# A change to a kernel

A Trainium2 kernel in raw Bass. Each change is traced through the code before it is run; then its result is given, and at the end why.

## The inputs

From the reference program:

~~~python
D_MODEL = 1024
BATCH = 1
SEQ = 256
DEPTH = 2
HY_WIDTH = 768
HY_EMB = 33
HY_FFN = 64
HY_FAST_DECAY_PCT = 0.3
HY_SLOW_DECAY_PCT = 1.5
HY_TARGET = 1e-2
HEAD_DIM = 64
ATT_GROUPS = ((128, 1), (512, 4), (2048, 16))
HEADS_PER_GROUP = 4
N_HEADS = HEADS_PER_GROUP * len(ATT_GROUPS)
ATT_WIDTH = N_HEADS * HEAD_DIM
ATT_OUT = HEADS_PER_GROUP * HEAD_DIM
ROPE_THETA = 10000.0
N_BRANCHES = 2
IN_SPLITS = (3 * HY_WIDTH, ATT_WIDTH, ATT_WIDTH, ATT_WIDTH, D_MODEL, D_MODEL)
IN_COLS = sum(IN_SPLITS)
N_EXPERTS = 16
N_GROUPS = 4
EXPERTS_PER_GROUP = N_EXPERTS // N_GROUPS
TOP_K = 2
D_EXPERT = 512
NORM_EPS = 1e-6
MASK_VALUE = -1e30
kernel_name = "hybrid_hyena_dilated_attn_grouped_moe_encoder"
_drawn_inputs = setup_inputs
def setup_inputs(seed: int = 0) -> dict:
    key = jax.random.key(seed)
    ks = iter(jax.random.split(key, 32))
    def nrm(shape, scale):
        return jax.random.normal(next(ks), shape, jnp.float32) * scale
    D, E, F = D_MODEL, N_EXPERTS, D_EXPERT
    C3 = 3 * HY_WIDTH
    return {
        "x": nrm((BATCH, SEQ, D), 1.0),
        "c": nrm((BATCH, D), 1.0),
        "norm1_g": 1.0 + nrm((DEPTH, D), 0.02),
        "norm2_g": 1.0 + nrm((DEPTH, D), 0.02),
        "w_ada": nrm((DEPTH, D, 6 * D), D ** -0.5),
        "b_ada": nrm((DEPTH, 6 * D), 0.02),
        "w_in": nrm((DEPTH, D, IN_COLS), D ** -0.5),
        "w_sc": nrm((DEPTH, 3, C3), 3 ** -0.5),
        "b_sc": nrm((DEPTH, C3), 0.02),
        "hf_w1": nrm((DEPTH, HY_EMB, HY_FFN), HY_EMB ** -0.5),
        "hf_b1": nrm((DEPTH, HY_FFN), 0.1),
        "hf_w2": nrm((DEPTH, HY_FFN, HY_FFN), HY_FFN ** -0.5),
        "hf_b2": nrm((DEPTH, HY_FFN), 0.1),
        "hf_w3": nrm((DEPTH, HY_FFN, HY_FFN), HY_FFN ** -0.5),
        "hf_b3": nrm((DEPTH, HY_FFN), 0.1),
        "hf_w4": nrm((DEPTH, HY_FFN, 2 * HY_WIDTH), 0.01),
        "hf_freq": 1.0 + nrm((DEPTH, HY_FFN), 0.01),
        "hy_bias": nrm((DEPTH, HY_WIDTH), 0.5),
        "w_br_h": nrm((DEPTH, HY_WIDTH, D), HY_WIDTH ** -0.5),
        "w_br_a": nrm((DEPTH, ATT_OUT, D), ATT_OUT ** -0.5),
        "w_out": nrm((DEPTH, D, D), D ** -0.5),
        "router_w": nrm((D, E), D ** -0.5),
        "router_bias": nrm((E,), 0.01),
        "moe_w1": nrm((DEPTH, E, D, F), D ** -0.5),
        "moe_w3": nrm((DEPTH, E, D, F), D ** -0.5),
        "moe_w2": nrm((DEPTH, E, F, D), F ** -0.5),
        "final_g": 1.0 + nrm((D,), 0.02),
    }
def setup_inputs(seed=0):
    import zlib
    import numpy as np
    out = dict(_drawn_inputs(seed))
    spreads = {}
    factors = {'hf_freq': 8.0, 'final_g': 2.796}
    for name, (base, spread) in spreads.items():
        noise = np.random.default_rng([zlib.crc32(name.encode()), seed]).standard_normal(out[name].shape)
        drawn = base * np.exp(spread * noise) if base else spread * noise
        out[name] = __import__('jax').numpy.asarray(drawn.astype(out[name].dtype))
    for name, factor in factors.items():
        out[name] = (out[name] * factor).astype(out[name].dtype)
    return out
~~~

## The kernel

This version passes the check below. Parts that the changes do not touch are left out, as marked.

~~~python
from contextlib import ExitStack
import numpy as np
import concourse.bass as bass
from concourse import mybir
F32 = mybir.dt.float32
I32 = mybir.dt.int32
ALU = mybir.AluOpType
ACT = mybir.ActivationFunctionType
AX = mybir.AxisListType
P = 128
D = 1024
SEQ = 256
DEPTH = 2
NT = SEQ // P
ND = D // P
HY = 768
NH_CH = HY // P
NSC = 3 * NH_CH
EMB = 33
FFN = 64
HD = 64
HALF = HD // 2
GROUPS = 3
# ... lines 24 to 33 left out
EPS = 1e-6
NEG = -1e30
CAP = 64
EXTRA = SEQ // CAP - 1
PAIRS = NE // 2
W = 512
HW2 = HY // 2
# ... lines 41 to 46 stand in the diff
N_BLOCKS = N_HEAD + BPP * PAIRS
RING = 6
PER_SLOT = N_BLOCKS // RING
assert N_BLOCKS % RING == 0 and N_HEAD % RING == 0
C_ID = 0
C_CT = C_ID + P
C_ST = C_CT + NT * SEQ
C_IC = C_ST + NT * SEQ
C_IS = C_IC + NT * SEQ
C_COS = C_IS + NT * SEQ
C_SIN = C_COS + SEQ
# ... lines 58 to 62 left out
C_ALL = C_DESC + NE
# ... lines 64 to 66 left out
R_BSC = R_WSC + 3 * NSC
R_HYB = R_BSC + NSC
# ... lines 69 to 77 left out
def constants():
    f64 = np.float64
    tab = np.zeros((P, C_ALL), f64)
    tab[:, C_ID:C_ID + P] = np.eye(P)
# ... lines 82 to 88 left out
    for t in range(NT):
        rows = slice(t * P, (t + 1) * P)
        tab[:, C_CT + t * SEQ:C_CT + (t + 1) * SEQ] = cos[rows]
        tab[:, C_ST + t * SEQ:C_ST + (t + 1) * SEQ] = sin[rows]
        tab[:, C_IC + t * SEQ:C_IC + (t + 1) * SEQ] = (cos * wt).T[rows] / (2 * SEQ)
        tab[:, C_IS + t * SEQ:C_IS + (t + 1) * SEQ] = (sin * wt).T[rows] / (2 * SEQ)
# ... lines 95 to 97 left out
    tab[:, C_COS:C_COS + SEQ] = np.tile(np.cos(ang), (P // HALF, 1))
    tab[:, C_SIN:C_SIN + SEQ] = -np.tile(np.sin(ang), (P // HALF, 1))
    tab[:, C_SIN + SEQ:C_SIN + 2 * SEQ] = np.tile(np.sin(ang), (P // HALF, 1))
    for t in range(NT):
        q = t * P + np.arange(P)
        tab[:, C_MASK + t * SEQ:C_MASK + (t + 1) * SEQ] = np.where(np.abs(q[:, None] - tok[None, :]) <= RADIUS, 0, NEG)
    for n, dil in enumerate(DILATION[1:]):
        q = np.arange(P)
        c = C_MASK + (NT + n) * SEQ
        tab[:, c:c + SEQ] = np.where((q[:, None] - tok[None, :]) % dil == 0, 0, NEG)
    tab[:, C_TRI:C_TRI + P] = np.triu(np.ones((P, P)), 1)
    tab[:, C_ONE:C_ONE + P] = 1.0
    tab[:, C_IOTA:C_IOTA + CAP] = np.arange(CAP)
    tab[:, C_DESC:C_DESC + NE] = NE - np.arange(NE)
    t = np.linspace(0.0, 1.0, SEQ, dtype=f32).astype(f64)
    deltas = np.linspace(np.log(1e-2) / 1.5, np.log(1e-2) / 0.3, HY, dtype=f32).astype(f64)
# ... lines 114 to 116 left out
    decay = np.stack([dec.reshape(NT, P, HY), dec_b.reshape(NT, P, HY)]).transpose(2, 0, 1, 3)
# ... lines 118 to 121 left out
    return (tab.astype(f32), np.ascontiguousarray(decay.astype(f32)), np.ascontiguousarray(zz.T.astype(f32)))
def trunk_kernel(nc, t, out):
    with ExitStack() as ctx:
# ... lines 125 to 131 left out
        xn = sb("xn", [P, NT, D])
        hT = sb("hT", [P, ND, SEQ])
        g1b = sb("g1b", [P, D])
        g2b = sb("g2b", [P, D])
        Kr = sb("Kr", [P, 2, HY])
        Ks = sb("Ks", [P, 2, HY])
        KX = sb("KX", [P, HY])
        x0T = sb("x0T", [P, NH_CH, SEQ])
        zvT = sb("zvT", [P, NH_CH, SEQ])
# ... lines 141 to 145 left out
        hrow = sb("hrow", [4, FFN])
        vT = sb("vT", [P, R_ALL])
        bT = sb("bT", [P, 6 * ND])
        hvT = sb("hvT", [FFN, 4])
        modT = sb("modT", [P, 6 * ND])
        A1 = sb("A1", [P, ND])
        A2 = sb("A2", [P, ND])
        hw1 = sb("hw1", [EMB, FFN])
        hw2 = sb("hw2", [FFN, FFN])
        hw3 = sb("hw3", [FFN, FFN])
        ss = sb("ss", [P, NT])
        rs = sb("rs", [P, NT])
        eps = sb("eps", [P, 1])
# ... lines 159 to 162 left out
        AREA = 6656
        area = sb("area", [P, AREA])
        cut = [0]
        def region(size):
            a = area[:, cut[0]:cut[0] + size]
            cut[0] += size
# ... lines 169 to 180 stand in the diff
        vv = region(NT * HY).rearrange("p (t n) -> p t n", t=NT)
        qm = xn[:, :, :].rearrange("p t d -> p (t d)").rearrange("p (x h n) -> p x h n", x=2, h=HPG)
        sm_0 = region(2 * SEQ).rearrange("p (t n) -> p t n", t=NT)
        tmp = region(2 * SEQ)
        sm = [sm_0, tmp.rearrange("p (t n) -> p t n", t=NT)]
        acc = area[:, cut[0]:cut[0] + 2 * W].rearrange("p (b n) -> p b n", b=2)
        pT = region(2 * SEQ).rearrange("p (t n) -> p t n", t=NT)
        yat = region(NT * GW).rearrange("p (t n) -> p t n", t=NT)
        cut[0] = 0
        ztok = region(NT * HY).rearrange("p (t c) -> p t c", t=NT)
        Yr = region(2 * HY).rearrange("p (m c) -> p m c", m=2)
        Ys = region(2 * HY).rearrange("p (m c) -> p m c", m=2)
        ct = [region(HW2) for _ in range(4)]
        cut[0] = 0
        merged = region(NT * D).rearrange("p (t d) -> p t d", t=NT)
        mT = xn[:, :, :].rearrange("p t d -> p (t d)").rearrange("p (k n) -> p k n", k=ND)
        sg = region(2 * NT * W).rearrange("p (b t n) -> p b t n", b=2, t=NT)
        mtmp = region(W)
        cut[0] = 0
        yacc = region(NT * D).rearrange("p (t d) -> p t d", t=NT)
        hg = hT[:, :, 0:P]
        hg_x = hT[:, :, P:2 * P]
        sel = region(NT * P).rearrange("p (t s) -> p t s", t=NT)
        selg = region(NT * P).rearrange("p (t s) -> p t s", t=NT)
        selT = region(SEQ)
        sil = region(FE)
        act = region(FE)
        actT = region(FE).rearrange("p (f s) -> p f s", f=NF)
        yS = region(D)
        posc = region(NT * 2).rearrange("p (t j) -> p t j", t=NT)
        gatec = region(NT * 2).rearrange("p (t j) -> p t j", t=NT)
        rt_at = cut[0]
        rt = [region(NT * NE) for _ in range(13)]
# ... lines 214 to 219 left out
        Krf = Kr[:, :, :].rearrange("p m c -> p (m c)")
# ... lines 221 to 224 left out
        sel_x = KX[:, 0:NT * P].rearrange("p (t s) -> p t s", t=NT)
        selg_x = KX[:, NT * P:2 * NT * P].rearrange("p (t s) -> p t s", t=NT)
# ... lines 227 to 229 left out
        bank = [ctx.enter_context(nc.psum_tensor(f"bank{i}", [P, 512], F32)) for i in range(8)]
        ident = cst[:, C_ID:C_ID + P]
        ctab = cst[:, C_CT:C_CT + NT * SEQ].rearrange("p (t f) -> p t f", t=NT)
        stab = cst[:, C_ST:C_ST + NT * SEQ].rearrange("p (t f) -> p t f", t=NT)
# ... lines 234 to 248 left out
        s_filter = sem("s_filter")
# ... lines 250 to 254 left out
        a_chain = sem("a_chain")
# ... lines 256 to 266 left out
        v_fu = sem("v_fu")
        a_fh = sem("a_fh")
        p_kt = sem("p_kt")
        v_kt = sem("v_kt")
        p_ks = sem("p_ks")
        a_ks = sem("a_ks")
        v_kx = sem("v_kx")
        a_sq = sem("a_sq")
        v_xn = sem("v_xn")
        p_tr = sem("p_tr")
        v_hT = sem("v_hT")
        p_u = sem("p_u")
        a_u = sem("a_u")
        v_u = sem("v_u")
# ... lines 281 to 316 left out
        v_layer = sem("v_layer")
# ... lines 318 to 322 left out
        def skip(eng, signals, at, times):
            for name, k in signals.items():
                at.wait_before(eng, name)
                eng.sem_inc(at.s[name], times * k)
        def first_credit(eng, signals):
            for sems in (main, ovf):
                for name in signals:
                    eng.sem_inc(sems[name], CREDIT)
# ... lines 331 to 345 left out
        stream = [("ada", b) for b in range(N_EARLY)]
        for c in range(NSC):
            if c % 4 == 3:
                stream.append(("in", c // 4))
            if c % 2 and c // 2 < N_ADA - N_EARLY:
                stream.append(("ada", N_EARLY + c // 2))
        stream += [("in", b) for b in range(NSC // 4, IN_A)]
# ... lines 353 to 358 stand in the diff
        block = ctx.enter_context(nc.Block())
        @block.sync
        def _(sp):
            sp.sem_inc(slots_free, RING)
            sp.wait_ge(s_start, 16 * N_START)
            sp.wait_ge(s_small, 16 * N_SMALL)
            with sp.Fori(0, DEPTH) as L:
                def load(n, dst, src):
                    sp.wait_ge(slots_free, L * N_BLOCKS + (n + 1))
                    sp.dma_start(dst, src).then_inc(slot_in[n % RING], 16)
                for n, (kind, b) in enumerate(stream):
                    if n == N_EARLY:
                        sp.wait_ge(s_filter, (L + 1) * 32)
                        sp.sem_inc(s_settled, 1)
# ... lines 373 to 378 left out
                    else:
                        src = {"ada": t["w_ada"], "in": t["w_in"], "out": t["w_out"]}[kind]
                        load(n, ring[n % RING][:, :].rearrange("p (k f) -> p k f", f=W),
                             src[L, :, b * W:(b + 1) * W].rearrange("(k p) f -> p k f", p=P))
# ... lines 383 to 391 left out
        def _(pool):
            with pool.Fori(0, DEPTH) as L:
# ... lines 394 to 410 left out
                for dst, src in loads:
                    pool.dma_start(dst, src).then_inc(s_small, 16)
                pool.wait_ge(v_layer, L + 1)
                settle(pool)
                pool.dma_start(decay, t["decay"]).then_inc(s_filter, 16)
                pool.dma_start(hw4, t["hf_w4"][L, :, :]).then_inc(s_filter, 16)
# ... lines 417 to 424 stand in the diff
                pool.wait_ge(p_br, (L + 1) * 8)
            pool.wait_ge(s_out, 16 * NT)
        @block.tensor
        def _(pe):
            def mm(dst, lhsT, rhs, start, stop):
                return pe.matmul(dst, lhsT, rhs, start=start, stop=stop, skip_group_check=True)
# ... lines 431 to 434 left out
            def free_after(done, value, n=1):
                pe.wait_ge(done, value)
                pe.sem_inc(slots_free, n)
            with pe.Fori(0, DEPTH) as L:
# ... lines 439 to 444 left out
                pe.wait_ge(v_layer, L + 1)
                pe.transpose(bank[6][:, 0:R_ALL], vrow[0:R_ALL, :], ident[0:R_ALL, 0:R_ALL])
                pe.transpose(bank[6][:, P:P + 6 * ND], brow[:, :], ident[0:6 * ND, 0:6 * ND])
                pe.transpose(bank[6][0:FFN, 2 * P:2 * P + 4], hrow[:, :], ident[0:4, 0:4]).then_inc(p_vec, 1)
                def ada_post(n):
                    pe.wait_ge(v_ada, L * N_ADA + n + 1)
                    if n // 2 in (2, 5):
# ... lines 452 to 454 left out
                        mm(bank[7][:, :], ones, acc[:, n % 2, :], True, True).then_inc(p_mod, 1)
                    else:
                        for j in range(4):
                            last = mm(bank[6][:, n * 4 + j:n * 4 + j + 1], acc[:, n % 2, j * P:(j + 1) * P],
                                      ones[:, 0:1], True, True)
                        last.then_inc(p_mod, 1)
                def ada(n):
# ... lines 462 to 464 left out
                    for h in range(2):
                        for j in range(4):
                            k = h * 4 + j
                            last = mm(bank[4 + n % 2][32 * j:32 * j + 32, :], cpad[:, k, :], w[:, k, :], h == 0, h == 1)
# ... lines 469 to 471 left out
                mm(bank[7][0:FFN, 0:SEQ], hw1[:, :], zpos[0:EMB, :], True, True).then_inc(p_fil, 1)
                ada(0)
                ada(1)
                for s, w in ((1, hw2), (2, hw3)):
                    pe.wait_ge(a_fh, L * 3 + s)
                    settle(pe)
                    mm(bank[7][0:FFN, 0:SEQ], w[:, :], fh[0:FFN, :], True, True).then_inc(p_fil, 1)
                    ada_post(2 * s - 2)
                    if s == 1:
                        ada(2)
                        ada_post(1)
# ... lines 483 to 516 stand in the diff
                        for tt in range(NT):
                            last = pe.transpose(bank[k // 2][:, (k % 2) * SEQ + tt * P:(k % 2) * SEQ + (tt + 1) * P],
# ... lines 519 to 546 stand in the diff
                    w = block_of("in", b)
                    if g >= 2:
                        pe.wait_ge(v_qk, L * 6 + g - 1)
                    for xx in range(2):
                        for k in range(ND):
                            for hh in range(HPG):
                                a = o + hh * HD + xx * HALF
                                last = mm(bank[4 + g % 2][hh * HALF:(hh + 1) * HALF, xx * SEQ:(xx + 1) * SEQ],
                                          w[:, k, a:a + HALF], hT[:, k, :], k == 0, k == ND - 1)
# ... lines 556 to 560 left out
                for tt in range(NT):
                    for half in range(2):
                        b, o, n = (7, GW, GW) if half == 0 else (8, 0, W)
                        w = block_of("in", b)
                        for k in range(ND):
                            last = mm(bank[6 + half][:, 0:n], hT[:, k, tt * P:(tt + 1) * P], w[:, k, o:o + n],
                                      k == 0, k == ND - 1)
                        last.then_inc(p_v, 1)
# ... lines 569 to 574 stand in the diff
                def scores(h):
                    g = h // HPG
                    pe.wait_ge(v_qm, L * GROUPS + g + 1)
                    if h >= 2:
                        pe.wait_ge(v_s, L * HEADS + h - 1)
                    for qt in range(NT):
                        for xx in range(2):
                            last = mm(bank[h % 2][:, qt * SEQ:(qt + 1) * SEQ], qm[:, xx, h % HPG, qt * P:(qt + 1) * P],
# ... lines 583 to 593 left out
                def values(h):
                    pe.wait_ge(a_pt, L * HEADS + h + 1)
                    for qt in range(NT):
                        for kt in range(NT):
                            last = mm(bank[4 + 2 * qt + h // 8][:, (h % 8) * HD:(h % 8 + 1) * HD],
# ... lines 599 to 615 left out
                for tt in range(NT):
                    for half in range(2):
                        for j in range(3):
                            c = half * 3 + j
                            last = pe.transpose(bank[1 + tt * 2 + half][:, j * P:(j + 1) * P],
                                                zvT[:, c, tt * P:(tt + 1) * P], ident)
# ... lines 622 to 624 left out
                for m in range(2):
                    for n in range(2):
# ... lines 627 to 630 left out
                        for s, tab in enumerate((ctab, stab)):
                            for tt in range(NT):
                                last = mm(bank[2 * (u % 2) + s][:, 0:HW2], tab[:, tt, m * P:(m + 1) * P],
                                          ztok[:, tt, n * HW2:(n + 1) * HW2], tt == 0, tt == NT - 1)
# ... lines 635 to 637 left out
                for c in range(NH_CH):
# ... lines 639 to 641 left out
                    for spec, tab in ((Yr, ictab), (Ys, istab)):
# ... lines 643 to 694 left out
                pe.wait_ge(v_hT, (L + 1) * 8)
# ... lines 696 to 705 left out
                mm(bank[5][:, 2 * NE:3 * NE], ones, rb[oh][:, 1, :], False, True).then_inc(p_pos, 1)
# ... lines 707 to 716 left out
                def up(at, buf, arrived, last_use):
                    at.wait(pe, "a_hg")
                    for which in range(2):
# ... lines 720 to 729 left out
                        if which == 0:
                            at.wait(pe, "p_up", 1)
                            settle(pe)
                            with pe.If(last_use):
                                pe.sem_inc(slots_free, 2)
# ... lines 735 to 762 left out
                with pe.Fori(0, PAIRS) as pr:
# ... lines 764 to 775 left out
                    with pe.If(n <= CAP):
                        pe.sem_inc(slots_free, 2)
# ... lines 778 to 785 left out
                    with pe.Else():
# ... lines 787 to 790 left out
                        with pe.Fori(0, EXTRA) as b:
                            ob = At(ovf, run * EXTRA + b)
                            with pe.If(n > b * CAP + CAP):
# ... lines 794 to 797 left out
                                with pe.If(n <= b * CAP + 2 * CAP):
                                    pe.sem_inc(slots_free, 2)
# ... lines 800 to 809 left out
                    pe.sem_inc(slots_free, 2)
# ... lines 811 to 813 left out
        def _(sc):
# ... lines 815 to 821 left out
            ]
            assert len(starts) == N_START
            for dst, src in starts:
                sc.dma_start(dst, src).then_inc(s_start, 16)
            first_credit(sc, ACT_SIGNALS)
            sc.wait_ge(p_c, 1)
# ... lines 828 to 836 stand in the diff
                                             accum_out=ss[:, tt:tt + 1])
# ... lines 838 to 862 stand in the diff
                        o, n = (0, GW) if half == 0 else (GW, W)
                        sc.activation(vv[:, tt, o:o + n], bank[6 + half][:, 0:n], ACT.Copy).then_inc(a_v, 1)
                for h in range(HEADS):
                    sc.wait_ge(v_s, L * HEADS + h + 1)
                    for qt in range(NT):
                        last = sc.activation(sm[h % 2][:, qt, :], sm[h % 2][:, qt, :], ACT.Exp,
# ... lines 869 to 874 left out
                    sc.activation(pT[:, :, :].rearrange("p t n -> p (t n)"), bank[2 + h % 2][:, :], ACT.Copy)\
# ... lines 876 to 879 left out
                sc.activation(yatT[:, :, :].rearrange("p c n -> p (c n)"), bank[0][:, :], ACT.Copy).then_inc(a_yat, 1)
                for tt in range(NT):
                    for half in range(2):
                        sc.wait_ge(p_zt, L * 4 + 2 * tt + half + 1)
                        sc.activation(ztok[:, tt, half * HW2:(half + 1) * HW2],
                                      bank[1 + tt * 2 + half][:, 0:HW2], ACT.Copy).then_inc(a_zt, 1)
# ... lines 886 to 891 left out
                for j in range(4):
                    sc.wait_ge(p_mt, L * 4 + j + 1)
                    sc.activation(mT[:, 2 * j:2 * j + 2, :].rearrange("p k n -> p (k n)"), bank[4 + j][:, :], ACT.Copy)\
# ... lines 895 to 899 left out
                def rows_to_h(at, buf):
                    at.wait(sc, "p_hg", 1)
                    for k in range(4):
                        last = sc.activation(buf[6][:, k, :], bank[2][:, k * P:(k + 1) * P], ACT.Identity,
                                             bias=modT[:, 3 * ND + k:3 * ND + k + 1], scale=A2[:, k:k + 1])
                    last.then_inc(at.s["a_hg"], 1)
                def middle(at, buf):
# ... lines 907 to 909 left out
                    sc.activation(buf[2], bank[4][:, 0:SEQ], ACT.Copy).then_inc(at.s["a_selT"], 1)
                    at.wait(sc, "p_actT")
                    sc.activation(actT[:, :, :].rearrange("p f s -> p (f s)"), bank[5][:, :], ACT.Copy)\
                      .then_inc(at.s["a_actT"], 1)
                    at.wait(sc, "p_down", 1)
                    sc.activation(buf[3][:, 0:W], bank[6][:, :], ACT.Copy).then_inc(at.s["a_yS"], 1)
# ... lines 916 to 936 left out
            sc.wait_ge(v_layer, DEPTH + 1)
            sc.dma_start(fing, t["final_g"].rearrange("(a n) -> a n", a=1).to_broadcast([P, D])).then_inc(s_fing, 16)
            sc.wait_ge(v_layer, DEPTH + 1)
            for tt in range(NT):
                last = sc.activation(xn[:, tt, :], x[:, tt, :], ACT.Square, scale=D ** -0.5,
# ... lines 942 to 944 left out
            sc.activation(rs[:, :], ss[:, :], ACT.Sqrt, bias=eps[:, :]).then_inc(a_sq, 1)
            for tt in range(NT):
                sc.wait_ge(v_fin, tt + 1)
                sc.dma_start(out[0, tt * P:(tt + 1) * P, :], xn[:, tt, :]).then_inc(s_out, 16)
            sc.wait_ge(s_out, 16 * NT)
        @block.vector
        def _(dv):
            first_credit(dv, DVE_SIGNALS)
            dv.sem_inc(v_layer, 1)
            dv.memset(eps[:, :], EPS)
            dv.memset(cpad[:, :, :], 0.0).then_inc(v_c, 1)
            dv.wait_ge(a_c, 1)
            dv.wait_ge(v_c, 1)
            dv.tensor_tensor(cpad[:, :, 0:1].rearrange("p k a -> p (k a)"), bank[0][:, 0:ND], stat[:, 0, 0:ND], ALU.mult)\
              .then_inc(v_c, 1)
            dv.wait_ge(s_start, 16 * N_START)
            count = [0]
            def rsqrt(link):
                link(dv.reciprocal(rs[:, :], rs[:, :]))
                link(dv.tensor_scalar(ss[:, :], ss[:, :], EPS, -0.5, ALU.add, ALU.mult))
                link(dv.tensor_tensor(ss[:, :], ss[:, :], rs[:, :], ALU.mult))
                link(dv.tensor_tensor(ss[:, :], ss[:, :], rs[:, :], ALU.mult))
                link(dv.scalar_tensor_tensor(rs[:, :], ss[:, :], 1.5, rs[:, :], ALU.add, ALU.mult))
            with dv.Fori(0, DEPTH) as L:
                def link(ins):
                    count[0] += 1
                    ins.then_inc(v_chain, 1)
                    dv.wait_ge(v_chain, L * N_CHAIN + count[0])
# ... lines 973 to 975 left out
                dv.tensor_copy(hvT[:, :], bank[6][0:FFN, 2 * P:2 * P + 4]).then_inc(v_vec, 1)
# ... lines 977 to 981 left out
                    dv.tensor_copy(acc[:, n % 2, :], bank[4 + n % 2][:, :]).then_inc(v_ada, 1)
                def ada_gate(n):
                    if n // 2 in (2, 5):
                        g = g1b if n // 2 == 2 else g2b
                        cols = slice((n % 2) * W, (n % 2 + 1) * W)
# ... lines 987 to 992 stand in the diff
                    if s >= 1:
                        dv.wait_ge(a_fh, L * 3 + s)
                    link(dv.tensor_scalar(u_, bank[7][0:FFN, 0:SEQ], hvT[:, s:s + 1], hvT[:, 3:4], ALU.add, ALU.mult))
                    link(dv.tensor_scalar(k_, u_, INV2PI, MAGIC, ALU.mult, ALU.add))
                    link(dv.tensor_scalar(k_, k_, MAGIC, None, ALU.subtract))
                    link(dv.scalar_tensor_tensor(u_, k_, -TWOPI_HI, u_, ALU.mult, ALU.add))
                    link(dv.scalar_tensor_tensor(u_, k_, -TWOPI_LO, u_, ALU.mult, ALU.add))
                    dv.tensor_scalar(u_, u_, PI_SAFE, -PI_SAFE, ALU.min, ALU.max).then_inc(v_fu, 1)
# ... lines 1001 to 1051 stand in the diff
                    last = dv.scalar_tensor_tensor(dst[:, 0:SEQ - 1], src[:, 1:SEQ], vT[:, w2c:w2c + 1],
                                                   dst[:, 0:SEQ - 1], ALU.mult, ALU.add)
                    if c >= 2 * NH_CH:
                        link(last)
                        z = zvT[:, c - 2 * NH_CH, :]
                        last = dv.tensor_tensor(z, z, dst, ALU.mult)
                    last.then_inc(v_u, 1)
                    if c % 2:
                        n = N_EARLY + c // 2
                        if n < N_ADA:
# ... lines 1062 to 1067 stand in the diff
                dv.scalar_tensor_tensor(A2[:, :], modT[:, 4 * ND:5 * ND], 1.0, vT[:, R_N2:R_N2 + ND],
                                        ALU.add, ALU.mult).then_inc(v_A2, 1)
                dv.wait_ge(v_A2, L + 1)
                dv.wait_ge(v_u, (L + 1) * NSC)
                for g in range(2 * GROUPS):
                    dv.wait_ge(p_qk, L * 6 + g + 1)
                    dst = (qr if g < GROUPS else kr)[:, g % GROUPS, :, :]
                    src = bank[4 + g % 2]
                    tv = tmp.rearrange("p (x n) -> p x n", x=2)
                    for xx in range(2):
                        dv.tensor_tensor(dst[:, xx, :], src[:, xx * SEQ:(xx + 1) * SEQ], rcos, ALU.mult)
                    for xx in range(2):
                        last = dv.tensor_tensor(tv[:, xx, :], src[:, (1 - xx) * SEQ:(2 - xx) * SEQ],
                                                rsin[:, xx * SEQ:(xx + 1) * SEQ], ALU.mult)
                    link(last)
                    dv.tensor_tensor(dst, dst, tv, ALU.add).then_inc(v_qk, 1)
                    dv.wait_ge(v_qk, L * 6 + g + 1)
                dv.wait_ge(g_qm, L + 1)
                for h in range(HEADS):
                    g = h // HPG
                    if h % HPG == 0:
                        if h:
                            dv.wait_ge(p_s, L * HEADS + h)
                        for hh in range(HPG):
                            rows = slice(hh * HALF, (hh + 1) * HALF)
# ... lines 1093 to 1098 left out
                    for qt in range(NT):
                        last = dv.tensor_tensor_reduce(out=sm[h % 2][:, qt, :], in0=bank[h % 2][:, qt * SEQ:(qt + 1) * SEQ],
                                                       in1=mask(g, qt), scale=1.0, scalar=-3e38, op0=ALU.add, op1=ALU.max,
# ... lines 1102 to 1115 left out
                for g in range(GROUPS):
                    last = dv.tensor_tensor(d_[:, g, :], m_[:, g, :], M_, ALU.subtract)
# ... lines 1118 to 1123 left out
                link(dv.tensor_tensor(M_, w_[:, 0, :], w_[:, 1, :], ALU.add))
                link(dv.tensor_tensor(M_, M_, w_[:, 2, :], ALU.add))
# ... lines 1126 to 1130 left out
                for qt in range(NT):
                    for g in range(GROUPS):
                        for hh in range(HPG):
                            h = g * HPG + hh
                            o = bank[4 + 2 * qt + h // 8][:, (h % 8) * HD:(h % 8 + 1) * HD]
                            dst = yat[:, qt, hh * HD:(hh + 1) * HD]
                            wq = w_[:, g, hh * NT + qt:hh * NT + qt + 1]
                            if g == 0:
                                last = dv.tensor_scalar(dst, o, wq, None, ALU.mult)
                            else:
                                last = dv.scalar_tensor_tensor(dst, o, wq, dst, ALU.mult, ALU.add)
# ... lines 1142 to 1147 stand in the diff
                        dv.wait_ge(p_z, L * 4 + u + 1)
                        if u:
                            dv.wait_ge(v_z, L * 4 + u)
                        cols = slice(n * HW2, (n + 1) * HW2)
                        zr, zs = bank[2 * (u % 2)][:, 0:HW2], bank[2 * (u % 2) + 1][:, 0:HW2]
                        kx = KX[:, cols] if m == 0 else Kr[:, 1, cols]
                        dv.tensor_tensor(ct[0], zr, Kr[:, m, cols], ALU.mult)
                        dv.tensor_tensor(ct[1], zs, Ks[:, m, cols], ALU.mult)
                        dv.tensor_tensor(ct[2], zr, Ks[:, m, cols], ALU.mult)
                        link(dv.tensor_tensor(ct[3], zs, kx, ALU.mult))
                        dv.tensor_tensor(Yr[:, m, cols], ct[0], ct[1], ALU.subtract)
                        dv.tensor_tensor(Ys[:, m, cols], ct[2], ct[3], ALU.add).then_inc(v_z, 1)
                        u += 1
                for c in range(NH_CH):
                    dv.wait_ge(p_y, L * NH_CH + c + 1)
                    link(dv.scalar_tensor_tensor(zvT[:, c, :], zvT[:, c, :], vT[:, R_HYB + c:R_HYB + c + 1],
                                                 bank[4 + c % 4][:, 0:SEQ], ALU.mult, ALU.add))
                    dv.tensor_tensor(x0T[:, c, :], x0T[:, c, :], zvT[:, c, :], ALU.mult).then_inc(v_y, 1)
                for q in range(4):
                    for tt in range(NT):
                        dv.wait_ge(a_gate, L * 8 + 2 * q + tt + 1)
                        dv.wait_ge(p_br, L * 8 + 2 * q + tt + 1)
                        cols = slice((q % 2) * W, (q % 2 + 1) * W)
                        if q < 2:
                            dv.tensor_tensor(merged[:, tt, cols], bank[2 + tt][:, :], sg[:, q % 2, tt, :], ALU.mult)\
                              .then_inc(v_br, 1)
                        else:
                            link(dv.tensor_tensor(mtmp, bank[2 + tt][:, :], sg[:, q % 2, tt, :], ALU.mult))
                            dv.tensor_tensor(merged[:, tt, cols], merged[:, tt, cols], mtmp, ALU.add).then_inc(v_br, 1)
                            dv.wait_ge(v_br, L * 8 + 2 * q + tt + 1)
                for n in range(2):
                    for tt in range(NT):
                        dv.wait_ge(p_wo, L * 4 + 2 * n + tt + 1)
                        cols = slice(n * W, (n + 1) * W)
                        link(dv.tensor_tensor(mtmp, bank[2 * n + tt][:, :], g1b[:, cols], ALU.mult))
                        link_last = dv.tensor_tensor(x[:, tt, cols], x[:, tt, cols], mtmp, ALU.add)
                        link_last.then_inc(v_wo, 1)
                        dv.wait_ge(v_wo, L * 4 + 2 * n + tt + 1)
                norm(1, L * 2 + 2).then_inc(v_xn, 1)
                to_h(1, A2, 3 * ND)
                link(dv.memset(yacc, 0.0))
                dv.wait_ge(a_lg, L + 1)
                for tt in range(NT):
                    last = dv.tensor_tensor(rb[biased][:, tt, :], rb[score][:, tt, :], rbias[:, :], ALU.add)
                link(last)
                b4, p4, q4 = g4[biased], g4[pair], g4[tA]
                for tt in range(NT):
                    dv.tensor_tensor(p4[:, tt, :, 0:3], b4[:, tt, :, 0:3], b4[:, tt, :, 1:4], ALU.add)
                    dv.tensor_tensor(p4[:, tt, :, 3:4], b4[:, tt, :, 0:1], b4[:, tt, :, 3:4], ALU.add)
                    last = dv.tensor_tensor(q4[:, tt, :, 0:2], b4[:, tt, :, 0:2], b4[:, tt, :, 2:4], ALU.add)
# ... lines 1198 to 1203 left out
                def first_max(dst, src, width, mx, key):
                    link(dv.tensor_reduce(mx, src, AX.X, ALU.max))
                    for tt in range(NT):
                        last = dv.scalar_tensor_tensor(key[:, tt, :], src[:, tt, :], mx[:, tt:tt + 1],
# ... lines 1208 to 1210 left out
                    for tt in range(NT):
                        last = dv.tensor_scalar(dst[:, tt, :], key[:, tt, :], mx[:, tt:tt + 1], None, ALU.is_equal)
# ... lines 1213 to 1227 left out
                dv.tensor_tensor(rt[oh], rt[oh1], rt[oh2], ALU.add).then_inc(v_oh, 1)
# ... lines 1229 to 1243 left out
                def select(at, buf, col):
# ... lines 1245 to 1249 left out
                    for tt in range(NT):
                        for j in range(2):
                            cols = slice(j * CAP, (j + 1) * CAP)
# ... lines 1253 to 1269 left out
                def accumulate(at):
                    k = 0
                    for tt in (1, 0):
                        for n in range(2):
                            k += 1
                            cols = slice(n * W, (n + 1) * W)
# ... lines 1276 to 1283 left out
                with dv.Fori(0, PAIRS) as pr:
# ... lines 1285 to 1294 left out
                    with dv.If(n > CAP):
                        dv.tensor_scalar(rt[pos_], rt[pos_], float(CAP), None, ALU.subtract).then_inc(v_ovf, 1)
# ... lines 1297 to 1302 left out
                    with dv.If(n <= CAP):
                        skip(dv, DVE_SIGNALS, At(ovf, run * EXTRA), EXTRA)
                        dv.sem_inc(v_ovf, EXTRA + 1)
                    with dv.Else():
                        with dv.Fori(0, EXTRA) as b:
                            ob = At(ovf, run * EXTRA + b)
                            with dv.If(b > 0):
                                dv.tensor_scalar(rt[pos_], rt[pos_], float(CAP), None, ALU.subtract).then_inc(v_ovf, 1)
# ... lines 1311 to 1321 left out
                        dv.tensor_scalar(rt[pos_], rt[pos_], float(CAP * EXTRA), None, ALU.add).then_inc(v_ovf, 1)
# ... lines 1323 to 1328 left out
                last.then_inc(v_layer, 1)
                assert count[0] == N_CHAIN, count[0]
            L = DEPTH
            dv.wait_ge(a_sq, 2 * DEPTH + 1)
# ... lines 1333 to 1360 left out
~~~

## The check

Each version is built for the chip and then run in the instruction-level simulator with its race detector on. The run must end, and the outputs must be finite and agree with the reference within bounds. A version can fail by a data race, a semaphore race, a deadlock, NaN or inf, wrong values, a read of memory that it has not written, or a refusal by the build. The simulator fills memory that was never written with NaN and refuses most reads of bytes that still belong to an earlier tile. The race detector takes semaphore waits and drains, with what follows from them, as order. Queue order serves between TensorE's matmuls and transposes, except in the row-tile case below; on another engine it does not order a compute instruction's write after an earlier compute instruction's read, whatever the distance. It also counts as data races, when nothing orders them, two engines on one PSUM bank and 32-partition quadrant, reads included; two matmuls from different row tiles of one tiling mode into one bank and quadrant; and two Pool instructions in which different Q7 cores both read or both write the same 16 partitions, the cores being counted from each operand's start partition. A wait on an engine's compute instruction covers its earlier compute instructions. Most reads of SBUF or PSUM bytes last written under another tensor's name are refused, padding included.

## Change 1, to the kernel above

~~~diff
--- before.py
+++ after.py
@@ -41,6 +41,8 @@
 SCALE = HD ** -0.5
 N_ADA = 6 * D // W
 IN_A = 9
+C_SPEC = 5
+C_NYQ = C_SPEC + 4
 N_EARLY = 4
 N_HEAD = N_ADA + IN_A + 7 + 2
 BPP = 6
@@ -169,12 +171,11 @@
             assert cut[0] <= AREA, cut[0]
             return a
         decay = region(2 * NT * HY).rearrange("p (b t c) -> p b t c", b=2, t=NT)
-        kfb = [a[:, :, :].rearrange("p k n -> p (k n)").rearrange("p (t c) -> p t c", t=NT) for a in (x0T, zvT)]
         fu = region(SEQ)
         fk = region(SEQ)
         fh = region(SEQ)
         zpos = yatT[:, 0, :]
-        hw4 = xn[:, :, :].rearrange("p t d -> p (t d)")[0:FFN, 0:2 * HY]
+        hw4 = region(2 * HY)[0:FFN, :]
         cut[0] = 0
         qr = region(GROUPS * 2 * SEQ).rearrange("p (g x n) -> p g x n", g=GROUPS, x=2)
         kr = region(GROUPS * 2 * SEQ).rearrange("p (g x n) -> p g x n", g=GROUPS, x=2)
@@ -353,6 +354,10 @@
         stream += [("in", 9), ("brh", 0), ("in", 10), ("brh", 1), ("in", 11), ("in", 12), ("bra", 0), ("out", 0), ("out", 1)]
         assert len(stream) == N_HEAD
         at_ = {key: n for n, key in enumerate(stream)}
+        def taps_after(c):
+            return range(2 * c, 2 * c + 2) if c < 4 else ()
+        def spectra_after(c):
+            return range(2 * (c - C_SPEC), 2 * (c - C_SPEC) + 2) if C_SPEC <= c < C_SPEC + 4 else ()
         s_settled = sem("s_settled")
         def settle(eng):
             eng.sem_inc(s_settled, 1)
@@ -417,8 +422,6 @@
                 for n, g in ((2, g1b), (5, g2b)):
                     pool.dma_start(g[:, :], t["b_ada"][L, n * D:(n + 1) * D].rearrange("(a n) -> a n", a=1)
                                    .to_broadcast([P, D])).then_inc(s_gbias, 16)
-                pool.wait_ge(a_ks, (L + 1) * 8)
-                pool.wait_ge(v_kx, (L + 1) * 2)
                 pool.wait_ge(p_tr, L * 8 + 4)
                 settle(pool)
                 pool.memset(qm, 0.0).then_inc(g_qm, 1)
@@ -483,34 +486,6 @@
                         ada(3)
                     else:
                         ada_post(3)
-                pe.wait_ge(a_fh, (L + 1) * 3)
-                pe.wait_ge(s_filter, (L + 1) * 32)
-                u = 0
-                for b in range(2):
-                    for lt in range(NT):
-                        for n in range(2):
-                            if u >= 4:
-                                pe.wait_ge(v_kt, L * 10 + u - 3)
-                            mm(bank[u % 4][:, 0:HW2], fh[0:FFN, lt * P:(lt + 1) * P],
-                               hw4[:, b * HY + n * HW2:b * HY + (n + 1) * HW2], True, True).then_inc(p_kt, 1)
-                            u += 1
-                pe.wait_ge(v_kt, (L + 1) * 10)
-                u = 0
-                for b, tab in ((0, ctab), (1, stab)):
-                    for m in range(2):
-                        for n in range(2):
-                            if u >= 4:
-                                pe.wait_ge(a_ks, L * 8 + u - 3)
-                            for lt in range(NT):
-                                last = mm(bank[u % 4][:, 0:HW2], tab[:, lt, m * P:(m + 1) * P],
-                                          decay[:, b, lt, n * HW2:(n + 1) * HW2], lt == 0, lt == NT - 1)
-                            last.then_inc(p_ks, 1)
-                            u += 1
-                for n in range(2):
-                    for lt in range(NT):
-                        last = mm(bank[4 + n][0:1, 0:HW2], stab[:, lt, 0:1],
-                                  decay[:, 0, lt, n * HW2:(n + 1) * HW2], lt == 0, lt == NT - 1)
-                last.then_inc(p_ks, 1)
                 def transposes_to_h(q):
                     pe.wait_ge(v_xn, L * 2 + q + 1)
                     for k in range(ND):
@@ -519,28 +494,57 @@
                                                 xn[:, tt, k * P:(k + 1) * P], ident)
                         if k % 2:
                             last.then_inc(p_tr, 1)
-                pe.wait_ge(a_ks, (L + 1) * 8)
                 transposes_to_h(0)
+                def taps(u):
+                    if u == 0:
+                        pe.wait_ge(a_fh, (L + 1) * 3)
+                        pe.wait_ge(s_filter, (L + 1) * 32)
+                    b, lt, n = u // (2 * NT), u // 2 % NT, u % 2
+                    if u >= 2:
+                        pe.wait_ge(v_kt, L * 10 + u - 1)
+                    mm(bank[2 + n][:, 0:HW2], fh[0:FFN, lt * P:(lt + 1) * P],
+                       hw4[:, b * HY + n * HW2:b * HY + (n + 1) * HW2], True, True).then_inc(p_kt, 1)
+                def spectrum(u):
+                    b, m, n = u // 4, u // 2 % 2, u % 2
+                    if u < 2:
+                        pe.wait_ge(v_kt, (L + 1) * 10)
+                    else:
+                        pe.wait_ge(a_ks, L * 8 + u - 1)
+                    for lt in range(NT):
+                        last = mm(bank[2 + n][:, 0:HW2], (ctab, stab)[b][:, lt, m * P:(m + 1) * P],
+                                  decay[:, b, lt, n * HW2:(n + 1) * HW2], lt == 0, lt == NT - 1)
+                    last.then_inc(p_ks, 1)
+                def nyquist():
+                    pe.wait_ge(a_ks, (L + 1) * 8)
+                    for n in range(2):
+                        for lt in range(NT):
+                            last = mm(bank[2 + n][0:1, 0:HW2], stab[:, lt, 0:1],
+                                      decay[:, 0, lt, n * HW2:(n + 1) * HW2], lt == 0, lt == NT - 1)
+                    last.then_inc(p_ks, 1)
                 for c in range(NSC):
                     w = block_of("in", c // 4)
-                    if c >= 4:
-                        pe.wait_ge(v_u, L * NSC + c - 3)
+                    if c >= 2:
+                        pe.wait_ge(v_u, L * NSC + c - 1)
                     for k in range(ND):
                         if c == 0 and k % 2 == 0:
                             pe.wait_ge(v_hT, L * 8 + k // 2 + 1)
-                        last = mm(bank[c % 4][:, 0:SEQ], w[:, k, (c % 4) * P:(c % 4 + 1) * P], hT[:, k, :],
+                        last = mm(bank[c % 2][:, 0:SEQ], w[:, k, (c % 4) * P:(c % 4 + 1) * P], hT[:, k, :],
                                   k == 0, k == ND - 1)
                     last.then_inc(p_u, 1)
                     if c % 4 == 3:
                         free_after(p_u, L * NSC + c + 1)
                     if c % 2:
                         n = N_EARLY + c // 2
-                        if n == N_EARLY:
-                            pe.wait_ge(v_kx, (L + 1) * 2)
                         if n < N_ADA:
                             ada(n)
                         if N_EARLY < n <= N_ADA:
                             ada_post(n - 1)
+                    for u in taps_after(c):
+                        taps(u)
+                    for u in spectra_after(c):
+                        spectrum(u)
+                    if c == C_NYQ:
+                        nyquist()
                 for g in range(2 * GROUPS):
                     col = NSC * P + g * GW
                     b, o = col // W, col % W
@@ -569,6 +573,7 @@
                     if tt == 0:
                         pe.wait_ge(a_v, L * 4 + 2)
                 free_after(p_v, L * 4 + 4, 2)
+                pe.wait_ge(v_kx, (L + 1) * 2)
                 pe.wait_ge(v_u, (L + 1) * NSC)
                 pe.wait_ge(v_qk, (L + 1) * 6)
                 pe.wait_ge(a_v, (L + 1) * 4)
@@ -828,9 +833,6 @@
             sc.activation(stat[:, 0, 0:ND], bank[0][:, 0:ND], ACT.Sigmoid).then_inc(a_c, 1)
             sc.wait_ge(s_start, 16 * N_START)
             with sc.Fori(0, DEPTH) as L:
-                for s in range(3):
-                    sc.wait_ge(v_fu, L * 3 + s + 1)
-                    sc.activation(fh[0:FFN, :], fu[0:FFN, :], ACT.Sin).then_inc(a_fh, 1)
                 def squares(q):
                     for tt in range(NT):
                         last = sc.activation(xn[:, tt, :], x[:, tt, :], ACT.Square, scale=D ** -0.5,
@@ -838,25 +840,24 @@
                     last.then_inc(a_chain, 1)
                     sc.wait_ge(a_chain, L * 2 + q + 1)
                     sc.activation(rs[:, :], ss[:, :], ACT.Sqrt, bias=eps[:, :]).then_inc(a_sq, 1)
-                sc.wait_ge(p_kt, (L + 1) * 8)
                 sc.wait_ge(v_layer, L + 1)
                 squares(0)
-                u = 0
-                for dst in (Kr, Ks):
-                    for m in range(2):
-                        for n in range(2):
-                            sc.wait_ge(p_ks, L * 9 + u + 1)
-                            sc.activation(dst[:, m, n * HW2:(n + 1) * HW2], bank[u % 4][:, 0:HW2], ACT.Copy)\
-                              .then_inc(a_ks, 1)
-                            u += 1
+                for s in range(3):
+                    sc.wait_ge(v_fu, L * 3 + s + 1)
+                    sc.activation(fh[0:FFN, :], fu[0:FFN, :], ACT.Sin).then_inc(a_fh, 1)
                 for c in range(NSC):
                     sc.wait_ge(p_u, L * NSC + c + 1)
                     if c >= 2 * NH_CH + 1:
                         sc.wait_ge(v_u, L * NSC + c)
                     dst = x0T[:, c, :] if c < NH_CH else zvT[:, c - NH_CH, :] if c < 2 * NH_CH else tmp[:, 0:SEQ]
-                    sc.activation(dst, bank[c % 4][:, 0:SEQ], ACT.Identity,
+                    sc.activation(dst, bank[c % 2][:, 0:SEQ], ACT.Identity,
                                   bias=vT[:, R_BSC + c:R_BSC + c + 1],
                                   scale=vT[:, R_WSC + NSC + c:R_WSC + NSC + c + 1]).then_inc(a_u, 1)
+                    for u in spectra_after(c):
+                        b, m, n = u // 4, u // 2 % 2, u % 2
+                        sc.wait_ge(p_ks, L * 9 + u + 1)
+                        sc.activation((Kr, Ks)[b][:, m, n * HW2:(n + 1) * HW2], bank[2 + n][:, 0:HW2], ACT.Copy)\
+                          .then_inc(a_ks, 1)
                 for tt in range(NT):
                     for half in range(2):
                         sc.wait_ge(p_v, L * 4 + 2 * tt + half + 1)
@@ -987,6 +988,19 @@
                         dv.wait_ge(s_gbias, (L + 1) * 32)
                         dv.wait_ge(p_mod, L * N_ADA + n + 1)
                         dv.tensor_tensor(g[:, cols], bank[7][:, :], g[:, cols], ALU.add).then_inc(v_mod, 1)
+                def norm(q, nsq):
+                    dv.wait_ge(a_sq, nsq)
+                    rsqrt(link)
+                    for tt in range(NT):
+                        last = dv.tensor_scalar(xn[:, tt, :], x[:, tt, :], rs[:, tt:tt + 1], None, ALU.mult)
+                    return last
+                def to_h(q, A, shift):
+                    for j in range(4):
+                        dv.wait_ge(p_tr, L * 8 + 4 * q + j + 1)
+                        for k in (2 * j, 2 * j + 1):
+                            last = dv.tensor_scalar(hT[:, k, :], bank[j][:, (k % 2) * SEQ:(k % 2 + 1) * SEQ],
+                                                    A[:, k:k + 1], modT[:, shift + k:shift + k + 1], ALU.mult, ALU.add)
+                        last.then_inc(v_hT, 1)
                 u_, k_ = fu[0:FFN, :], fk[0:FFN, :]
                 for s in range(3):
                     dv.wait_ge(p_fil, L * 3 + s + 1)
@@ -1001,51 +1015,40 @@
                     if s < 2:
                         ada_copy(2 * s)
                         ada_copy(2 * s + 1)
+                    if s == 0:
+                        norm(0, L * 2 + 1).then_inc(v_xn, 1)
                 dv.wait_ge(p_mod, L * N_ADA + N_EARLY)
                 cols = slice(0, 2 * ND)
                 link(dv.tensor_tensor(modT[:, cols], bank[6][:, cols], bT[:, cols], ALU.add))
                 dv.scalar_tensor_tensor(A1[:, :], modT[:, ND:2 * ND], 1.0, vT[:, R_N1:R_N1 + ND], ALU.add, ALU.mult)\
                   .then_inc(v_A1, 1)
                 dv.wait_ge(v_A1, L + 1)
-                dv.wait_ge(s_filter, (L + 1) * 32)
-                u = 0
-                for b in range(2):
-                    for lt in range(NT):
-                        for n in range(2):
-                            dv.wait_ge(p_kt, L * 8 + u + 1)
-                            cols = slice(n * HW2, (n + 1) * HW2)
-                            dv.tensor_tensor(kfb[b][:, lt, cols], bank[u % 4][:, 0:HW2], decay[:, b, lt, cols], ALU.mult)\
-                              .then_inc(v_kt, 1)
-                            u += 1
-                dv.wait_ge(v_kt, L * 10 + 8)
-                dv.tensor_tensor(decay[:, 0, :, :], kfb[0], kfb[1], ALU.add).then_inc(v_kt, 1)
-                dv.tensor_tensor(decay[:, 1, :, :], kfb[0], kfb[1], ALU.subtract).then_inc(v_kt, 1)
-                def norm(q, nsq):
-                    dv.wait_ge(a_sq, nsq)
-                    rsqrt(link)
-                    for tt in range(NT):
-                        last = dv.tensor_scalar(xn[:, tt, :], x[:, tt, :], rs[:, tt:tt + 1], None, ALU.mult)
-                    return last
-                def to_h(q, A, shift):
-                    for j in range(4):
-                        dv.wait_ge(p_tr, L * 8 + 4 * q + j + 1)
-                        for k in (2 * j, 2 * j + 1):
-                            last = dv.tensor_scalar(hT[:, k, :], bank[j][:, (k % 2) * SEQ:(k % 2 + 1) * SEQ],
-                                                    A[:, k:k + 1], modT[:, shift + k:shift + k + 1], ALU.mult, ALU.add)
-                        last.then_inc(v_hT, 1)
-                norm(0, L * 2 + 1).then_inc(v_xn, 1)
-                dv.wait_ge(a_ks, (L + 1) * 8)
-                dv.wait_ge(p_ks, (L + 1) * 9)
-                link(dv.tensor_copy(KX[:, :], Kr[:, 0, :]))
-                for n in range(2):
-                    last = dv.tensor_copy(KX[0:1, n * HW2:(n + 1) * HW2], bank[4 + n][0:1, 0:HW2])
-                last.then_inc(v_kx, 1)
-                dv.memset(Ks[0:1, 0, :], 0.0).then_inc(v_kx, 1)
                 to_h(0, A1, 0)
+                def decayed(u):
+                    b, lt, n = u // (2 * NT), u // 2 % NT, u % 2
+                    if u == 0:
+                        dv.wait_ge(s_filter, (L + 1) * 32)
+                    dv.wait_ge(p_kt, L * 8 + u + 1)
+                    part = decay[:, b, lt, n * HW2:(n + 1) * HW2]
+                    dv.tensor_tensor(part, bank[2 + n][:, 0:HW2], part, ALU.mult).then_inc(v_kt, 1)
+                def directions():
+                    dv.wait_ge(v_kt, L * 10 + 8)
+                    dv.tensor_tensor(decay[:, 0, :, :], decay[:, 0, :, :], decay[:, 1, :, :], ALU.add).then_inc(v_kt, 1)
+                    dv.wait_ge(v_kt, L * 10 + 9)
+                    dv.scalar_tensor_tensor(decay[:, 1, :, :], decay[:, 1, :, :], -2.0, decay[:, 0, :, :],
+                                            ALU.mult, ALU.add).then_inc(v_kt, 1)
+                def nyquist_row():
+                    dv.wait_ge(a_ks, (L + 1) * 8)
+                    dv.wait_ge(p_ks, (L + 1) * 9)
+                    link(dv.tensor_copy(KX[:, :], Kr[:, 0, :]))
+                    for n in range(2):
+                        last = dv.tensor_copy(KX[0:1, n * HW2:(n + 1) * HW2], bank[2 + n][0:1, 0:HW2])
+                    last.then_inc(v_kx, 1)
+                    dv.memset(Ks[0:1, 0, :], 0.0).then_inc(v_kx, 1)
                 for c in range(NSC):
                     dv.wait_ge(a_u, L * NSC + c + 1)
                     dst = x0T[:, c, :] if c < NH_CH else zvT[:, c - NH_CH, :] if c < 2 * NH_CH else tmp[:, 0:SEQ]
-                    src = bank[c % 4]
+                    src = bank[c % 2]
                     link(dv.scalar_tensor_tensor(dst[:, 1:SEQ], src[:, 0:SEQ - 1], vT[:, R_WSC + c:R_WSC + c + 1],
                                                  dst[:, 1:SEQ], ALU.mult, ALU.add))
                     w2c = R_WSC + 2 * NSC + c
@@ -1062,6 +1065,12 @@
                             ada_copy(n)
                         if N_EARLY < n <= N_ADA:
                             ada_gate(n - 1)
+                    for u in taps_after(c):
+                        decayed(u)
+                    if c == 3:
+                        directions()
+                    if c == C_NYQ:
+                        nyquist_row()
                 dv.wait_ge(p_mod, (L + 1) * N_ADA)
                 cols = slice(3 * ND, 5 * ND)
                 link(dv.tensor_tensor(modT[:, cols], bank[6][:, cols], bT[:, cols], ALU.add))
@@ -1142,6 +1151,7 @@
                         if g < GROUPS - 1:
                             link(last)
                 last.then_inc(v_yat, 1)
+                dv.wait_ge(v_kx, (L + 1) * 2)
                 u = 0
                 for m in range(2):
                     for n in range(2):
~~~

### Trace

1. Hunks in order.
   - Constants C_SPEC=5 and C_NYQ=9.
   - `kfb` goes. `hw4` moves from `xn` into `area`.
   - `taps_after` and `spectra_after` place filter work inside the channel loop.
   - Pool drops its waits on a_ks and v_kx before `memset(qm)`.
   - PE loses the filter block and gains `taps`, `spectrum` and `nyquist` on banks 2 and 3. Channels use banks 0 and 1. It waits for v_kx later.
   - ACT drops the p_kt wait, runs `squares(0)` before the Sin loop, and copies spectra inside the channel loop.
   - DVE runs `norm(0)` after filter step s=0, multiplies `decay` in place, moves `nyquist_row`, and adds a v_kx wait before the spectral product.

2. Space and overlap in `area`, in fp32 columns: decay 0..3072, fu 3072, fk 3328, fh 3584..3840, hw4 3840..5376. The limit is 6656.
   - `acc` starts after qr 1536, kr 1536, vv 1536, sm_0 512 and tmp 512, at 5632, so hw4 does not meet it.
   - tmp is 5120..5632 and shares 256 columns with hw4. Its first writer is ACT at c=12, after `wait_ge(p_u, ... c + 1)`, which covers PE's taps of c=0..3.
   - vv and sm_0 are written after p_v and p_s, later still.
   - Across layers, hw4 falls on actT and yS. Pool's DMA waits on `v_layer` L+1; the closing waits of the expert part are left out, but decay already shared that gate.

3. Does PSUM order hold with two banks per role?
   - `transposes_to_h(0)` writes banks 0..3 after v_xn. DVE had earlier waited a_c, so the start's ACT read of bank 0 is covered.
   - c=0 writes bank 0 after v_hT ≥ 1, which frees bank 0. By k=6 it has waited v_hT ≥ 4, so banks 2 and 3 are free for taps 0 and 1.
   - c=2 waits v_u ≥ 1 and c=17 waits v_u ≥ 16, the DVE read of the bank's last user. Each such read followed a_u, so ACT's read is covered as well.

4. Taps: u=0,1 after c=0, u=6,7 after c=3. u=2 waits v_kt ≥ 1 and u=7 waits v_kt ≥ 6, each the reader two back on the same bank. `decayed` adds 8 and `directions` adds 2, making v_kt 10 per layer as before.
   - `spectrum(0)` after c=5 waits v_kt 10; that covers the reads of banks 2 and 3. u=7, after c=8, waits a_ks ≥ 6.
   - `nyquist` at c=9 waits a_ks 8, and DVE waits p_ks 9. The counts agree.

5. In-place values: decay[0] becomes a+b. After v_kt ≥ 9, decay[1] becomes -2b + (a+b) = a-b. This equals the removed subtract up to rounding. `Ks[0:1]` is zeroed after a_ks 8, and KX is read in the product after v_kx 2.

6. Could the engines deadlock? DVE's `norm(0)` waits a_sq L*2+1, which ACT now gives before any Sin. ACT's first Sin waits v_fu 1, which DVE gives before `norm(0)`. PE's next filter product waits a_fh 1, then `ada_post(0)` waits v_ada 1, given before `norm(0)`. At c=5 PE needs v_kt 10 from DVE's c=3, which needs a_u 4 from ACT's c=3; neither needs c=5. No cycle. The link count is unchanged: norm's five and nyquist's one only move.

7. Pool's `memset(qm)` writes xn. hw4 no longer lies there, and `p_tr, L * 8 + 4` covers the transposes, hence norm's and squares' writes. Closed.

8. ACT neighbours: which waits left with the removed lines? `wait_ge(v_fu, ...)` and `wait_ge(p_kt, ...)` both stood before `squares(0)`. Its last instruction is `sc.activation(rs[:, :], ss[:, :], ACT.Sqrt, bias=eps[:, :])`. Who writes eps? DVE: `dv.sem_inc(v_layer, 1)`, then `dv.memset(eps[:, :], EPS)`, then `dv.memset(cpad...).then_inc(v_c, 1)`. Before the change, v_fu 1, set by a later DVE instruction, ordered the memset before the Sqrt.

9. What orders it now, at L=0? ACT's waits before Sqrt are p_c ≥ 1, s_start, v_layer ≥ 1 and a_chain ≥ 1.
   - a_chain is ACT's own.
   - s_start counts DMAs that ACT issued.
   - v_layer ≥ 1 is met by the `sem_inc` that stands before the eps memset in DVE's stream, so it says nothing about it. Being a sequencer increment with no wait or drain before it, it would not be a completion signal for engine work anyway; the Trainium skill's PSUM page says that of an increment on a trailing nop.
   - p_c comes from PE. Its lines (431 to 434) are left out. It announces bank 0 for the Sigmoid, whose product DVE later writes into cpad. Nothing printed makes that step need a DVE result.
   - DVE's `wait_ge(a_c, 1)` puts ACT before DVE, the opposite direction.
   
   So the write of eps and its read by the Sqrt have no order in the printed lines.

10. Would it give NaN? The Sqrt comes after the input DMAs and two Squares of 1024 columns, and the eps memset is among DVE's first instructions, so the value is most likely present. The fault is the missing order. In layer 1, v_layer ≥ 2 is on a DVE instruction after the memset, so only layer 0 is exposed.

11. Other reads of `squares(0)`: x is loaded under s_start or written before v_layer. xn, ss and rs were last used before v_layer. x0T and zvT are written by ACT after p_u. These are ordered.

12. Weighing: the channel loop, bank sharing, counts and overlaps close. The eps read in layer 0 lost the v_fu wait that ordered it, and the remaining waits do not replace it unless the unseen PE lines behind p_c do. A race detector that follows waits should report the DVE memset against the ACT Sqrt. The forecast is a data race on eps.

Verdict before the run: it fails with a data race (chance of passing: 27 in 100).

### Result

The version failed with a data race.

~~~text
RaceCondition: Single-core race (core 0)
READ(eps) without proper synchronization with prior op WRITE(eps) which is DVE instruction #1, but this READ is only synchronized with DVE instructions through #0.
Prior Instruction I-2934 : DVE Memset out=[dt.float32@eps_set:[[1, 128], [1, 1]]] mode=Const constant=897988541 
Current Instruction I-2456 : ACT Activation wait:S[a_chain]>=R[Activation_tmp_2453] out=[dt.float32@rs_set:[[2, 128], [1, 2]]] in=[dt.float32@ss_set:[[2, 128], [1, 2]], dt.float32@eps_set:[[1, 128], [1, 1]], 1, 0] func=ActivationFunctionType.Sqrt  update:S[a_sq]++1
~~~

## Trying a fix

Steps 8 and 9 found this. The read is the ACT Sqrt I-2456 with `bias=eps[:, :]`; the write is the eps memset, DVE instruction #1, while ACT is ordered only through #0. The layer credit that ACT awaits should be signalled by that memset's completion.

~~~diff
--- before.py
+++ after.py
@@ -952,6 +952,5 @@
         def _(dv):
             first_credit(dv, DVE_SIGNALS)
-            dv.sem_inc(v_layer, 1)
-            dv.memset(eps[:, :], EPS)
+            dv.memset(eps[:, :], EPS).then_inc(v_layer, 1)
             dv.memset(cpad[:, :, :], 0.0).then_inc(v_c, 1)
             dv.wait_ge(a_c, 1)
~~~

ACT waits for `v_layer` at `L + 1` before `squares(0)`, so in layer 0 it now waits for the eps write itself. The total of `v_layer` stays the same, and the memset waits on nothing, so no cycle appears. The later increment follows DVE's wait on `v_c`, which covers the memset. The remaining risk is a second fault hidden by the first, in the moved filter work or in left-out lines; the printed overlaps and counts close. Chance of passing: 83 in 100.

The patched version passed the check.

The pass confirms that completion of the memset is the order that the Sqrt lacked in layer 0; the patched version was not run on a chip. The patch cures the fault and keeps the whole change. It also makes the first `v_layer` wait of Pool follow the memset, which it does not need. A wait on `v_c` at 1 in ACT before its layer loop would serve too, but was not run.

## Why change 1 failed

A wait covers the instruction whose completion meets it and what is ordered before that increment, not what the engine runs after it. In layer 0 `sc.wait_ge(v_layer, L + 1)` is met by the bare `dv.sem_inc(v_layer, 1)` ahead of the write. Before the change, `sc.wait_ge(v_fu, L * 3 + s + 1)` stood before `squares(0)` and covered the memset.

On a chip the same order is missing: the Trainium skill's PSUM page says engine-attached updates fire on completion, and an increment on a trailing nop is no completion signal. Two Squares run before the Sqrt, so a stale read is unlikely; not run.

The trace in hindsight. Steps 8 and 9 decided it, and they hold. The message also settles the doubt about the left-out PE lines behind `p_c`: they did not order the memset before the Sqrt. Step 9 rested on those unseen lines and said so. Step 10's "most likely present" is a guess that no chip run settles; the checker stopped on order, not on a value. Recounted: `v_kt` 8 + 2 = 10, `a_ks` 8, `p_ks` 9, `acc` from 5632, `hw4` 3840 to 5376; all agree. The patched version passed with the same PSUM sharing and filter order, so the check accepts what steps 2 to 7 closed. The trace named no second fault, and none showed.

To carry over. When work moves earlier on an engine, list every wait it used to follow and check that the remaining ones still order everything it reads or overwrites, constants included, such as a bias set once at the start. A semaphore raised by a bare increment ahead of the write says nothing of that write.
